# A change to a kernel

A Trainium2 kernel in raw Bass. Each change is traced through the code before it is run; then its result is given, and at the end why.

## The inputs

From the reference program:

~~~python
D_MODEL = 1024
BATCH = 1
SEQ = 256
DEPTH = 2
CTX_LEN = 256
GRID_W = 64
CONV_DIM = 512
CONV_K = 31
NA_HEADS = 8
HEAD_DIM = 64
NA_DIM = NA_HEADS * HEAD_DIM
NA_KH_MAX = 8
NA_KW = 16
ROPE_THETA = 10000.0
FFN_DIM = 2816
FFN_CONV_K = 3
N_BRANCH = 2
EPS = 1e-6
GLU_END = 2 * CONV_DIM
QKV_END = GLU_END + 3 * NA_DIM
IN_DIM = QKV_END + N_BRANCH * D_MODEL
N_MIXERS = 2
SB_HEADS = 16
SB_HEAD_DIM = D_MODEL // SB_HEADS
Q_BLOCK = 128
D_RNN = (D_MODEL * 5) // 4
LRU_BLOCKS = 10
LRU_BLOCK_W = D_RNN // LRU_BLOCKS
CONV_W = 4
LRU_C = 8.0
D_FF = ((8 * D_MODEL // 3 + 127) // 128) * 128
N_SUB = 3
MACARON_W = 0.5
N_SB_LAYERS = (DEPTH + 1) // 2
N_LRU_LAYERS = DEPTH // 2
_drawn_inputs = setup_inputs
def setup_inputs(seed=0):
    out = dict(first_inputs(seed))
    for name, value in second_inputs(seed + 1).items():
        if name != "x":
            out[name + "_2"] = value
    return out
def setup_inputs(seed=0):
    import zlib
    import numpy as np
    out = dict(_drawn_inputs(seed))
    spreads = {}
    factors = {'norm1_g': 8.0,
     'conv_dw_b': 6.096,
     'conv_ln_g': 8.0,
     'conv_ln_b': 8.0,
     'na_rpb': 8.0,
     'norm2_g': 5.443,
     'ffn_dw_b': 4.849,
     'lru_b_r_2': 7.524,
     'lru_b_i_2': 3.331,
     'final_norm_g_2': 2.803}
    for name, (base, spread) in spreads.items():
        noise = np.random.default_rng([zlib.crc32(name.encode()), seed]).standard_normal(out[name].shape)
        drawn = base * np.exp(spread * noise) if base else spread * noise
        out[name] = jnp.asarray(drawn.astype(out[name].dtype))
    for name, factor in factors.items():
        out[name] = (out[name] * factor).astype(out[name].dtype)
    return out
~~~

## The kernel

This version passes the check below. Parts that the changes do not touch are left out, as marked.

~~~python
from contextlib import ExitStack
from dataclasses import dataclass
import numpy as np
import concourse.bass as bass
from concourse import mybir
P = 128
D = 1024
T = 256
DC = D // P
GRID_W = 64
CONV_C, CONV_K = 4, 31
PAD = CONV_K // 2
UW = T + 2 * PAD + 2
HD = 64
NA_H, NA_C = 8, 4
SB_H = 16
FC = 22
FA = 12
RC = 10
SLAB = 16 * P
CONV_PIECES = 11
LN_AT = 6
HALF = SLAB // 2
EPS = 1e-6
# ... lines 25 to 31 stand in the diff
ALU = mybir.AluOpType
ACT = mybir.ActivationFunctionType
RADD = bass.bass_isa.ReduceOp.add
AXX = mybir.AxisListType.X
def param_columns():
    at, n = {}, 0
# ... lines 38 to 45 left out
        at[name] = (n, k)
        n += k
    return at, n
PCOL, NPARAM = param_columns()
TCOL = {"ident": (0, 128), "ones": (128, 128), "ntri": (256, 128), "nones": (384, 128), "cos": (512, 256),
# ... lines 51 to 54 left out
class Stage:
    kind: str
    src: tuple
# ... lines 58 to 65 stand in the diff
    x0: int = 0
    nxt: object = None
    norm_i: object = None
    after: object = None
def build(nc, a):
    plan = []
    def stage(kind, src, width, bodies, **kw):
        src = src if isinstance(src, tuple) else (src, src)
        width = width if isinstance(width, tuple) else (width, width)
        plan.append(("slabs", Stage(kind, src, width, bodies, **kw)))
    def norm(x, kind, l, v, need, dest="h"):
        plan.append(("norm", dict(x=x, kind=kind, l=l, v=v, need=need, dest=dest)))
# ... lines 78 to 99 stand in the diff
        for part in range(2):
            stage("down", a[f"w_dn{l}{f}{part}"], (FA, FC - FA)[part] * P, 4, kc=(FA, FC - FA)[part], mods=mods[1 + part],
                  arg=dict(x="x", kind="b", l=l, v=3 * sub + 2, need=base + 12, part=part, half=True))
# ... lines 103 to 121 stand in the diff
    plan.append(("lru", {}))
    stage("down", a["w_lout"], RC * P, 4, kc=RC,
          arg=dict(x="x", kind="b", l=1, v=5, need=2 * N_MOD_A + N_MOD_B + 24, part=2))
    ffn_b(1, 1, 2, (0, 0, 0))
    norm("x", "fb", 0, 0, 0, dest="y")
# ... lines 127 to 141 stand in the diff
                n_attn += 1
                n_bias += not s.arg["ctx"]
            if s.kind == "out":
                xn += 2 * n
            if s.kind == "down":
# ... lines 147 to 150 left out
        else:
# ... lines 152 to 155 left out
            if what == "norm":
# ... lines 157 to 159 left out
                s["fused"] = what1 == "slabs" and s1.kind in ("out", "down") and s1.arg["x"] == s["x"] and s1.kind
# ... lines 161 to 163 left out
                s["first_x"] = s["x"] == "x" and not had_x
                had_x = had_x or s["x"] == "x"
# ... lines 166 to 176 stand in the diff
            return ctx.enter_context(nc.sbuf_tensor(name, shape, dt))
        def sem(name):
            return ctx.enter_context(nc.semaphore(name))
        raw = sb("raw", [P, 2, SLAB])
        w_hi = sb("w_hi", [P, 2, SLAB], F32R)
        w_lo = sb("w_lo", [P, 2, SLAB], F32R)
        res = {"x": sb("x_res", [P, DC, T]), "ctx": sb("ctx_res", [P, DC, T])}
        h_hi = sb("h_hi", [P, DC, T], F32R)
        h_lo = sb("h_lo", [P, DC, T], F32R)
        e_at = -(-nc.sbuf_base // 32) * 32
        e_both = sb("e_both", [P, 2, FC, T], F32R)
# ... lines 188 to 194 stand in the diff
        tab = sb("tab", [P, NTAB])
        cols = sb("cols", [P, 4, 8])
        small = sb("small", [P, 8, RC])
        arena = sb("arena", [P, 11392])
        bias = sb("bias", [P, 2, 2, 256])
# ... lines 200 to 208 left out
        dst = {"q": view(0, NA_C, T), "k": view(1024, NA_C, T), "kc": view(3072, NA_C, T),
# ... lines 210 to 228 left out
        mod_first = [e_plain[:, e, DC * k:DC * (k + 1), :].rearrange("p a b -> p (a b)")
                     .rearrange("p (c k) -> p c k", c=2) for e in range(2) for k in range(2)] \
            + [view(9216, 2, D), modraw[:]]
        unused = res["x"][:, 0:4, :].rearrange("p a b -> p (a b)")
        pb = [ctx.enter_context(nc.psum_tensor(f"bank_pair{k}", [P, 2, 512], F32)) for k in range(2)]
        ps_t = ctx.enter_context(nc.psum_tensor("ps_t", [P, 2, 512], F32))
        ps_o = ctx.enter_context(nc.psum_tensor("ps_o", [P, 2, 512], F32))
        def pcol(name, k=0, n=1):
            at = PCOL[name][0] + k
            return par[:, at:at + n]
        def pview(name, k):
            at, n = PCOL[name]
            return par[:, at:at + n].rearrange("p (c k) -> p c k", k=k)
        def table(name):
            at, n = TCOL[name]
            return tab[:, at:at + n]
        raw_in = [sem("raw_in0"), sem("raw_in1")]
        hi_ready, lo_ready = sem("hi_ready"), sem("lo_ready")
# ... lines 247 to 253 stand in the diff
        dve_chain, act_chain = sem("dve_chain"), sem("act_chain")
        updated = sem("updated")
        sq_ready, sum_ready, ms_ready, std_ready = (sem(k) for k in ("sq_ready", "sum_ready", "ms_ready", "std_ready"))
        norm_ready, hn_hi, hn_lo = sem("norm_ready"), sem("hn_hi"), sem("hn_lo")
        norm_out = sem("norm_out")
        glu_sig, glu_mul = sem("glu_sig"), sem("glu_mul")
        q_copied, r_copied, q_roped, v_copied = (sem(k) for k in ("q_copied", "r_copied", "q_roped", "v_copied"))
        conv_tap = sem("conv_tap")
        ln_sum, ln_centred, ln_sq, ln_var, ln_ms, ln_std = (sem(f"ln_{k}") for k in
                                                            ("sum", "centred", "sq", "var", "ms", "std"))
        ln_scaled, ln_hi, ln_lo = sem("ln_scaled"), sem("ln_hi"), sem("ln_lo")
        bias_in = [sem("bias_in0"), sem("bias_in1")]
        att_s, att_max, att_exp, att_diag = sem("att_s"), sem("att_max"), sem("att_exp"), sem("att_diag")
        att_t, att_tc, att_o, att_hi, att_lo = (sem(f"att_{k}") for k in ("t", "tc", "o", "hi", "lo"))
        gate_copied = sem("gate_copied")
        gm_sig, gm_mul, gm_sum, gm_hi, gm_lo = (sem(f"gm_{k}") for k in ("sig", "mul", "sum", "hi", "lo"))
        up_lin, up_tap, up_silu, up_mul, up_hi, up_lo = (sem(f"up_{k}") for k in
                                                         ("lin", "tap", "silu", "mul", "hi", "lo"))
        upb_silu, upb_mul, upb_hi, upb_lo = (sem(f"upb_{k}") for k in ("silu", "mul", "hi", "lo"))
# ... lines 273 to 302 left out
        def wait_up(eng, s, value):
            if not isinstance(value, int) or value > 0:
                eng.wait_ge(s, value)
        @block.sync
        def _(sp):
            sp.dma_start(cact[:, 1, :], a["vectors"][:, D:2 * D]).then_inc(vec_in[1], 16)
            for k in range(6):
                sp.dma_start(mod_first[k], a["w_mod"][k].rearrange("p (c k) -> p c k", c=2)).then_inc(first_in[k], 16)
                if k == 0:
                    sp.dma_start(cact[:, 0, :], a["vectors"][:, 0:D]).then_inc(vec_in[0], 16)
                if k == 1:
                    sp.dma_start(res["ctx"][:], a["ctx"]).then_inc(setup_in[2], 16)
                if k == 3:
                    sp.dma_start(tab[:], a["tables"]).then_inc(setup_in[1], 16)
                    sp.dma_start(par[:], a["params"]).then_inc(setup_in[0], 16)
            def load(s, b, p):
                g = s.g0 + 2 * b + p
                wait_up(sp, lo_ready, 2 * g - 2)
# ... lines 321 to 328 stand in the diff
            load(first, 0, 1)
            for what, s in plan:
                if what == "norm" and s["kind"] == "fa":
                    sp.wait_ge(att_max, NA_H * n_attn)
                    sp.dma_start(masks, a["masks"]).then_inc(masks_in, 16)
# ... lines 334 to 340 left out
            if any(what == "norm" and s["dest"] == "y" for what, s in plan):
                for f in range(2):
                    sp.wait_ge(norm_out, DC + 4 * (f + 1))
                    sp.dma_start(a["y"][:, 4 * f:4 * f + 4, :], nsq[:, 4 * f:4 * f + 4, :]).then_inc(stored, 16)
                sp.wait_ge(stored, 32)
            else:
                sp.wait_ge(updated, xn)
                sp.dma_start(a["y"], res[a["cut_out"]][:]).then_inc(stored, 16)
# ... lines 349 to 389 stand in the diff
            def link(ins):
                chain[0] += 1
                ins.then_inc(act_chain, 1)
                act.wait_ge(act_chain, chain[0])
            def split_hi(nx, f):
                if nx is None:
# ... lines 396 to 398 left out
                if f == 0:
                    act.wait_ge(raw_in[p], 16 * (s.g0 // 2) + 16 + 16 * b)
# ... lines 401 to 417 stand in the diff
            act.wait_ge(setup_in[0], 16)
# ... lines 419 to 426 stand in the diff
                i, x = n["i"], res[n["x"]]
                if i == 0:
# ... lines 429 to 442 stand in the diff
                if n["dest"] == "h":
                    for k in range(DC):
# ... lines 445 to 447 left out
            def do_glu(s):
                def body(b, is_first, last):
                    for p in range(2):
                        g, e = s.g0 + 2 * b + p, s.e0 + 2 * b + p
                        prepare(split_hi, s, b, p, last)
# ... lines 453 to 459 stand in the diff
                def body(b, is_first, last):
                    for p in range(2):
# ... lines 462 to 465 left out
                        if r["rope"]:
                            wait_up(act, q_roped, e - 1)
                            o = scr[:, p, :, :]
                        else:
# ... lines 470 to 476 stand in the diff
                    for p in range(2):
                        g = s.g0 + 2 * b + p
                        j = 256 * (2 * b + p)
                        prepare(split_hi, s, b, p, last)
# ... lines 481 to 487 stand in the diff
            def do_gate(s):
                n = s.arg
                i, l, is_ctx = n["i"], n["l"], n["ctx"]
                a0, keys = NA_H * i, 256 if is_ctx else 512
# ... lines 492 to 495 left out
                for h in range(NA_H + 2):
                    if h < NA_H:
# ... lines 498 to 500 left out
                        for t in range(2):
                            ins = nc.scalar.activation(att_p[:, h % 2, t, 0:keys], att_p[:, h % 2, t, 0:keys], ACT.Exp,
                                                       bias=small[:, 4 + h % 2, t:t + 1],
                                                       accum_out=small[:, 6 + h % 2, t:t + 1])
                        ins.then_inc(att_exp, 1)
                    if 1 <= h <= NA_H:
# ... lines 507 to 511 left out
                        nc.scalar.activation(
                            att_pt[:, k % 2, 0:nk, :].rearrange("p k (t q) -> p t k q", t=2),
                            ps_t[:, :, 0:keys].rearrange("p t (k q) -> p t k q", q=P), ACT.Copy).then_inc(att_tc, 1)
                        act.wait_ge(half_done, 2 * (s.g0 + j) + 2)
                        nc.scalar.activation(gates[:, :, j, :], pb[j % 2][:, 0, :].rearrange("p (c t) -> p c t", c=2),
                                             ACT.Copy).then_inc(gate_copied, 1)
                    if h >= 2:
                        k = h - 2
                        r = HD * (k % 2)
# ... lines 521 to 528 stand in the diff
                            nc.scalar.activation(ln_y[:, 2 * k:2 * k + 2, :], cy[:, 2 * k:2 * k + 2, :], ACT.Square)\
# ... lines 530 to 533 left out
                for k in range(CONV_C):
                    act.wait_ge(ln_scaled, CONV_C * i + k + 1)
                    link(nc.scalar.activation(ln_y[:, k, :], cy[:, k, :], ACT.Silu, bias=pcol(f"ln_b{l}", k),
                                              scale=pcol(f"ln_g{l}", k)))
                    nc.scalar.activation(e_hi[:, k, :], ln_y[:, k, :], ACT.Copy).then_inc(ln_hi, 1)
# ... lines 539 to 541 left out
            def do_merge(s):
                def body(b, is_first, last):
                    for p in range(2):
                        prepare(split_hi, s, b, p, last)
                        for f in range(2):
# ... lines 547 to 553 stand in the diff
                n = 2 if s.kind == "out" else 1
                def body(b, is_first, last):
                    for p in range(2):
                        prepare(split_hi, s, b, p, last)
                        if s.norm_i is not None:
                            for q in range(n):
# ... lines 560 to 566 stand in the diff
                taps, fb = pview(f"ffn_w{l}", 3), pview(f"ffn_b{l}", 1)
                def step(b, p, last, has_tail):
# ... lines 569 to 571 left out
                    if has_tail:
                        act.wait_ge(up_tap, 4 * e)
                        nc.scalar.activation(scr[:, 1 - p, 1, :], scr[:, 1 - p, 1, :], ACT.Silu).then_inc(up_silu, 1)
                    act.wait_ge(half_done, 2 * g + 2)
                    wait_up(act, up_lo, e - 1)
                    nc.scalar.activation(scr[:, p, 0, :], pb[p][:, 0, 0:T], ACT.Identity,
                                         bias=fb[:, j, :], scale=taps[:, j, 1:2])
                    nc.scalar.activation(scr[:, p, 1, :], pb[p][:, 1, 0:T], ACT.Identity,
                                         bias=fb[:, FC + j, :], scale=taps[:, FC + j, 1:2]).then_inc(up_lin, 1)
                    if has_tail:
                        act.wait_ge(up_mul, e)
                        nc.scalar.activation(e_hi[:, j - 1, :], scr[:, 1 - p, 0, :], ACT.Copy).then_inc(up_hi, 1)
# ... lines 584 to 590 stand in the diff
                nc.scalar.activation(scr[:, 1, 1, :], scr[:, 1, 1, :], ACT.Silu).then_inc(up_silu, 1)
                act.wait_ge(up_mul, e)
                nc.scalar.activation(e_hi[:, FC - 1, :], scr[:, 1, 0, :], ACT.Copy).then_inc(up_hi, 1)
            def do_upb(s):
                def step(b, p, last, has_tail):
# ... lines 596 to 598 left out
                    if has_tail:
                        act.wait_ge(upb_mul, e)
                        nc.scalar.activation(e_hi[:, j - 1, :], scr[:, 1 - p, 1, :], ACT.Copy).then_inc(upb_hi, 1)
                    act.wait_ge(half_done, 2 * g + 2)
                    nc.scalar.activation(scr[:, p, 0, :], pb[p][:, 0, 0:T], ACT.Silu).then_inc(upb_silu, 1)
# ... lines 604 to 610 stand in the diff
            def do_stick(n):
                act.preload_act_table_set("natural_log_exp_and_others")
                for h in range(SB_H + 2):
                    if h < SB_H:
# ... lines 615 to 661 left out
            def do_lru(n):
                act.wait_ge(lru_gates, RC)
                for j in range(RC):
                    nc.scalar.activation(l_t[:, j, :], l_r[:, j, :], ACT.Tanh, scale=small[:, 2, j:j + 1])
                    ins = nc.scalar.activation(l_r[:, j, :], l_r[:, j, :], ACT.Exp, scale=small[:, 3, j:j + 1])
# ... lines 667 to 670 left out
                nc.scalar.activation(e_hi[:, 0:RC, :], l_gate, ACT.Copy).then_inc(lru_hi, 1)
# ... lines 672 to 678 left out
        def _(dve):
            chain = [0]
            def link(ins):
                chain[0] += 1
                ins.then_inc(dve_chain, 1)
                dve.wait_ge(dve_chain, chain[0])
            def split_lo(nx, f):
                if nx is None:
# ... lines 687 to 689 left out
                at = slice(HALF * f, HALF * f + w)
# ... lines 691 to 717 stand in the diff
            link(nc.vector.reciprocal(u_, v_))
# ... lines 719 to 731 left out
            def mod_vector(r, v, out, plus):
# ... lines 733 to 736 left out
                dve.wait_ge(mod_ctx_done if w else mod_done, 2 * r["need"])
# ... lines 738 to 778 left out
            def do_glu(s):
                pad_edges()
                def body(b, is_first, last):
                    for p in range(2):
                        j = 2 * b + p
                        prepare(split_lo, s, b, p, last)
# ... lines 785 to 791 stand in the diff
                l, k0, _ = piece
# ... lines 793 to 797 left out
                for n in range(n0, n1):
                    t, j = n // CONV_C, n % CONV_C
                    o, u = cy[:, j, :], u_pad[:, j, t:t + T]
                    if t == 0:
                        ins = nc.vector.tensor_scalar(o, u, w[:, j, 0:1], pcol(f"conv_b{l}", j), ALU.mult, ALU.add)
                    else:
                        dve.wait_ge(conv_tap, base + n - CONV_C + 1)
                        ins = nc.vector.scalar_tensor_tensor(out=o, in0=u, scalar=w[:, j, t:t + 1], in1=o,
                                                             op0=ALU.mult, op1=ALU.add)
                    ins.then_inc(conv_tap, 1)
            conv_i = [0]
            def do_q(s):
                r = s.arg
                def body(b, is_first, last):
                    for p in range(2):
                        j = 2 * (2 * b + p)
                        prepare(split_lo, s, b, p, last)
                        if r["rope"]:
                            dve.wait_ge(r_copied, s.e0 + 2 * b + p + 1)
                            q_in, q_sw, o = scr[:, p, :, :], scr2[:, p, :, :], dst[r["dst"]][:, j:j + 2, :]
# ... lines 818 to 820 left out
                            link(nc.vector.tensor_tensor(q_sw, q_sw, both("sin"), ALU.mult))
# ... lines 822 to 828 stand in the diff
                    for p in range(2):
# ... lines 830 to 836 stand in the diff
            def do_gate(s):
                n_ = s.arg
                i, l, is_ctx = n_["i"], n_["l"], n_["ctx"]
                a0, keys, width = NA_H * i, 256 if is_ctx else 512, CONV_C * P
                for h in range(NA_H + 2):
                    if h < NA_H:
                        dve.wait_ge(att_s, a0 + h + 1)
                        wait_up(dve, att_t, a0 + h - 1)
                        for t in range(2):
                            if not is_ctx:
                                if t == 0:
                                    dve.wait_ge(bias_in[h % 2], 16 * (NA_H // 2 * n_["n_bias"] + h // 2 + 1))
                                nc.vector.tensor_tensor(att_p[:, h % 2, t, 0:256], pb[t][:, 1, 0:256],
                                                        bias[:, h % 2, t, :], ALU.add)
                            ins = nc.vector.tensor_copy(att_p[:, h % 2, t, keys - 256:keys],
# ... lines 852 to 859 left out
                    if h < NA_H:
                        dve.wait_ge(att_exp, a0 + h + 1)
                        link(nc.vector.reciprocal(small[:, 6 + h % 2, 2:4], small[:, 6 + h % 2, 0:2]))
                        for t in range(2):
                            ins = nc.vector.tensor_scalar(diag[:, h % 2, t, :], table("ident"),
# ... lines 865 to 887 left out
                    if h == LN_AT + 2:
# ... lines 889 to 891 left out
                        for k in range(CONV_C):
# ... lines 893 to 899 stand in the diff
                        .then_inc(ln_lo, 1)
            def do_merge(s):
                def body(b, is_first, last):
                    for p in range(2):
# ... lines 904 to 916 left out
                        for f in range(2):
                            k = 2 * j + f
# ... lines 919 to 925 stand in the diff
                wait_up(dve, updated, x0)
# ... lines 927 to 929 left out
            def do_out(s):
# ... lines 931 to 933 left out
                def body(b, is_first, last):
                    for p in range(2):
# ... lines 936 to 938 left out
                        for q in range(2):
                            k = 2 * (2 * b + p) + q
# ... lines 941 to 947 stand in the diff
                x = res[r["x"]]
                if r["part"] != 1:
                    gate_columns(r, s.x0)
                gate = cols[:, 2, :].unsqueeze(2)
                def body(b, is_first, last):
                    for p in range(2):
# ... lines 954 to 956 left out
                        if r["part"] == 1:
                            dve.wait_ge(updated, s.x0 - 8 + j + 1)
# ... lines 959 to 965 stand in the diff
                def tail_mul(e, q):
# ... lines 967 to 973 left out
                def step(b, p, last, has_tail):
# ... lines 975 to 980 left out
                    for n, (q, left) in enumerate(((0, 1), (1, 1), (0, 0), (1, 0))):
# ... lines 982 to 985 left out
                        nc.vector.scalar_tensor_tensor(out=o, in0=i_, scalar=taps[:, FC * q + j, 0:1] if left else
                                                       taps[:, FC * q + j, 2:3], in1=o, op0=ALU.mult, op1=ALU.add)\
                            .then_inc(up_tap, 1)
                    if has_tail:
                        tail_lo(e, 1 - p, j - 1)
# ... lines 991 to 997 stand in the diff
            def do_upb(s):
# ... lines 999 to 1010 left out
                        .then_inc(upb_mul, 1)
# ... lines 1012 to 1018 stand in the diff
                dve.wait_ge(masks_in, 16)
                for h in range(SB_H + 2):
                    if 1 <= h <= SB_H:
# ... lines 1022 to 1041 left out
            def do_lin(s):
# ... lines 1043 to 1057 left out
                    if has_tail:
                        tail_lo(j - 1)
# ... lines 1060 to 1066 stand in the diff
                def body(b, is_first, last):
                    for p in range(2):
                        prepare(split_lo, s, b, p, last)
                sweep(dve, s, body)
            def do_lru(n):
# ... lines 1072 to 1078 left out
                for j in range(RC):
                    ins = nc.vector.tensor_tensor_scan(l_x[:, j, :], l_r[:, j, :], l_i[:, j, :], 0.0,
# ... lines 1081 to 1092 left out
        def _(pe):
# ... lines 1094 to 1110 left out
            def chunks(s, b, p, f):
                part = (s.arg or {}).get("part") if isinstance(s.arg, dict) else None
                if s.kind == "merge":
                    return [(e_hi[:, k, :], e_lo[:, k, :]) for k in range(DC)]
                if s.kind == "out":
                    at = 8 if s.arg["kind"] == "a" else 0
                    return [(e_hi[:, at + k, :], e_lo[:, at + k, :]) for k in range(DC)]
                if s.kind == "down":
                    at, n = FA if part == 1 else 0, s.kc // 2
# ... lines 1120 to 1123 left out
            def operands_ready(s, b, p, is_first):
# ... lines 1125 to 1132 left out
                if s.kind == "down" and p == 0 and is_first:
                    part = s.arg["part"]
# ... lines 1135 to 1156 left out
            def half(s, b, p, f, is_first):
                g = s.g0 + 2 * b + p
                pe.wait_ge(lo_ready, 2 * g + f + 1)
                if s.kind == "v":
                    for k in range(4 * f, 4 * f + 4):
                        for t in range(2):
                            x = [h[:, k, t * P:(t + 1) * P] for h in (h_hi, h_lo)]
                            w = [v[:, p, 256 * k:256 * (k + 1)] for v in (w_hi, w_lo)]
                            ins = mm3(pb[p][:, t, 0:256], x, w, k == 0, k == DC - 1)
                else:
                    xs = chunks(s, b, p, f)
                    n, one = len(xs), s.kind == "down"
                    for k, x in enumerate(xs):
# ... lines 1170 to 1179 left out
                        ins = mm3(o, (w_hi[:, p, c:c + P], w_lo[:, p, c:c + P]), x, start, stop)
# ... lines 1181 to 1315 left out
        at, n = TCOL[name]
# ... lines 1317 to 1348 left out
        at, n = PCOL[name]
# ... lines 1350 to 1383 left out
    vectors = np.concatenate([i["c"][0], i["c_ctx"], i["c_2"][0]])
# ... lines 1385 to 1414 left out
~~~

## The check

Each version is built for the chip and then run in the instruction-level simulator with its race detector on. The run must end, and the outputs must be finite and agree with the reference within bounds. A version can fail by a data race, a semaphore race, a deadlock, NaN or inf, wrong values, a read of memory that it has not written, or a refusal by the build. The simulator fills memory that was never written with NaN and refuses most reads of bytes that still belong to an earlier tile. The race detector takes semaphore waits and drains, with what follows from them, as order. Queue order serves between TensorE's matmuls and transposes, except in the row-tile case below; on another engine it does not order a compute instruction's write after an earlier compute instruction's read, whatever the distance. It also counts as data races, when nothing orders them, two engines on one PSUM bank and 32-partition quadrant, reads included; two matmuls from different row tiles of one tiling mode into one bank and quadrant; and two Pool instructions in which different Q7 cores both read or both write the same 16 partitions, the cores being counted from each operand's start partition. A wait on an engine's compute instruction covers its earlier compute instructions. Most reads of SBUF or PSUM bytes last written under another tensor's name are refused, padding included.

## Change 1, to the kernel above

~~~diff
--- before.py
+++ after.py
@@ -25,7 +25,7 @@
 N_MOD_A, N_MOD_B = 6 * D // 256, 9 * D // 256
 N_MOD = 2 * N_MOD_A + 2 * N_MOD_B
 N_FIRST = 8
-N_DOUBLE = N_MOD_A + 8
+N_DOUBLE = N_MOD_A + 9
 SERIES = 10
 F32 = mybir.dt.float32
 F32R = mybir.dt.float32r
@@ -58,8 +58,8 @@
     width: tuple
     bodies: int
     kc: int = 8
+    arg: object = None
     mods: int = 0
-    arg: object = None
     g0: int = 0
     m0: int = 0
     e0: int = 0
@@ -78,22 +78,23 @@
     def layer_a(l, x):
         dbl = l == 0 and x == "ctx"
         norm(x, "a", l, 0, l * N_MOD_A + 8)
-        stage("glu", a[f"w_glu{l}"], SLAB, 2, mods=1)
+        early = l == 0 and x == "ctx"
+        stage("glu", a[f"w_glu{l}"], SLAB, 2, mods=int(early))
         rope = x == "x"
         qk = "qr" if rope else "q"
-        stage(qk, a[f"w_q{l}"], SLAB, 1, mods=1, arg=dict(dst="q", rope=rope, scale=HD ** -0.5, conv=(l, 0, 2)))
-        stage(qk, a[f"w_k{l}"], SLAB, 1, mods=1, arg=dict(dst="k" if rope else "kc", rope=rope, scale=1.0, conv=(l, 2, 4)))
-        stage("v", a[f"w_v{l}"], SLAB, 1, mods=1, arg=dict(dst="v" if rope else "vc", conv=(l, 4, 6), heads=NA_H))
-        stage("gate", a[f"w_gate{l}"], SLAB, 4, mods=1, arg=dict(l=l, ctx=x == "ctx"))
-        stage("merge", a[f"w_merge{l}"], SLAB, 2, mods=1)
-        stage("out", a[f"w_out{l}"], SLAB, 2, mods=1 + l,
+        stage(qk, a[f"w_q{l}"], SLAB, 1, mods=int(early), arg=dict(dst="q", rope=rope, scale=HD ** -0.5, conv=(l, 0, 2)))
+        stage(qk, a[f"w_k{l}"], SLAB, 1, mods=int(early), arg=dict(dst="k" if rope else "kc", rope=rope, scale=1.0, conv=(l, 2, 4)))
+        stage("v", a[f"w_v{l}"], SLAB, 1, mods=int(early), arg=dict(dst="v" if rope else "vc", conv=(l, 4, 6), heads=NA_H))
+        stage("gate", a[f"w_gate{l}"], SLAB, 4, mods=int(early), arg=dict(l=l, ctx=x == "ctx"))
+        stage("merge", a[f"w_merge{l}"], SLAB, 2, mods=1 + early)
+        stage("out", a[f"w_out{l}"], SLAB, 2, mods=1 + (early or l == 1),
               arg=dict(x=x, kind="a", l=l, v=2, need=l * N_MOD_A + 12))
         norm(x, "a", l, 3, l * N_MOD_A + 20)
-        stage("upa", a[f"w_up{l}"], SLAB, FC // 2, mods=1, arg=dict(l=l))
+        stage("upa", a[f"w_up{l}"], SLAB, FC // 2, arg=dict(l=l))
         for part in range(2):
-            stage("down", a[f"w_down{l}{part}"], (FA, FC - FA)[part] * P, 4, kc=(FA, FC - FA)[part], mods=0 if dbl else 1,
+            stage("down", a[f"w_down{l}{part}"], (FA, FC - FA)[part] * P, 4, kc=(FA, FC - FA)[part], mods=1,
                   arg=dict(x=x, kind="a", l=l, v=5, need=(l + 1) * N_MOD_A, part=part))
-    def ffn_b(l, f, sub, mods):
+    def ffn_b(l, f, sub, mods=(1, 1, 1)):
         base = 2 * N_MOD_A + l * N_MOD_B + 12 * sub
         norm("x", "b", l, 3 * sub, base + 8)
         stage("upb", a[f"w_gu{l}{f}"], SLAB, FC // 2, mods=mods[0])
@@ -103,19 +104,19 @@
     layer_a(0, "ctx")
     layer_a(0, "x")
     norm("ctx", "a", 1, 0, N_MOD_A + 8)
-    stage("q", a["w_k1"], SLAB, 1, mods=1, arg=dict(dst="kc", rope=False, scale=1.0, conv=None))
-    stage("v", a["w_v1"], SLAB, 1, mods=2, arg=dict(dst="vc", conv=None, heads=NA_H))
+    stage("q", a["w_k1"], SLAB, 1, arg=dict(dst="kc", rope=False, scale=1.0, conv=None))
+    stage("v", a["w_v1"], SLAB, 1, arg=dict(dst="vc", conv=None, heads=NA_H))
     layer_a(1, "x")
     norm("x", "fa", 0, 0, 0, dest="x")
-    ffn_b(0, 0, 0, (1, 1, 1))
+    ffn_b(0, 0, 0)
     norm("x", "b", 0, 3, 2 * N_MOD_A + 20)
-    stage("q", a["w_sbq"], SLAB, 2, arg=dict(dst="sbq", rope=False, scale=HD ** -0.5, conv=None))
-    stage("q", a["w_sbk"], SLAB, 2, arg=dict(dst="sbk", rope=False, scale=1.0, conv=None))
-    stage("v", a["w_sbv"], SLAB, 2, arg=dict(dst="sbv", conv=None, heads=SB_H))
+    stage("q", a["w_sbq"], SLAB, 2, mods=1, arg=dict(dst="sbq", rope=False, scale=HD ** -0.5, conv=None))
+    stage("q", a["w_sbk"], SLAB, 2, mods=1, arg=dict(dst="sbk", rope=False, scale=1.0, conv=None))
+    stage("v", a["w_sbv"], SLAB, 2, mods=1, arg=dict(dst="sbv", conv=None, heads=SB_H))
     plan.append(("stick", {}))
-    stage("out", a["w_sbo"], SLAB, 2, arg=dict(x="x", kind="b", l=0, v=5, need=2 * N_MOD_A + 24))
-    ffn_b(0, 1, 2, (0, 0, 0))
-    ffn_b(1, 0, 0, (0, 0, 0))
+    stage("out", a["w_sbo"], SLAB, 2, mods=1, arg=dict(x="x", kind="b", l=0, v=5, need=2 * N_MOD_A + 24))
+    ffn_b(0, 1, 2)
+    ffn_b(1, 0, 0, (1, 1, 0))
     norm("x", "b", 1, 3, 2 * N_MOD_A + N_MOD_B + 20)
     stage("lin", a["w_lin"], SLAB, RC // 2)
     stage("lgate", a["w_lg"], 2 * P, RC // 2, kc=1)
@@ -127,15 +128,15 @@
     if a.get("cut"):
         plan = plan[:a["cut"]]
     g = xn = 0
+    n_out, last_entry, n_attn = 0, None, 0
     m = N_FIRST
-    n_out, last_entry, n_attn = 0, None, 0
     of_kind, seen, before, n_h, n_bias, had_x = {}, {}, None, 0, 0, False
     for what, s in plan:
         if what == "slabs":
             s.g0, s.m0, s.e0, s.x0 = g, m, of_kind.get(s.kind, 0), xn
+            m += s.mods * s.bodies
             n = 2 * s.bodies
             g += n
-            m += s.mods * s.bodies
             of_kind[s.kind] = s.e0 + n
             if s.kind == "gate":
                 s.arg.update(i=n_attn, n_bias=n_bias, had=dict(of_kind))
@@ -166,11 +167,9 @@
         if what == "slabs" and last_entry and last_entry[0] == "norm":
             s.after = last_entry[1]
         last_entry = (what, s)
-    n_mod = m
-    print("n_mod", n_mod)
     if "debug" in a:
         a["debug"].extend(plan)
-    assert n_mod <= N_MOD
+    assert m == N_MOD or "debug" in a, m
     first = next(s for what, s in plan if what == "slabs")
     with ExitStack() as ctx:
         def sb(name, shape, dt=F32):
@@ -188,7 +187,6 @@
         e_hi, e_lo = e_both[:, 0], e_both[:, 1]
         e_plain = nc.alloc_sbuf_tensor_at("e_plain", [P, 2, FC, T], F32, offset=e_at)
         modraw = sb("modraw", [P, 2, D])
-        modprod = sb("modprod", [P, 2, D])
         cact = sb("cact", [P, 2, D])
         modcol = sb("modcol", [P, 2, 2 * N_MOD])
         par = sb("par", [P, NPARAM])
@@ -247,7 +245,7 @@
         half_done = sem("half_done")
         setup_in = [sem(f"setup_in{k}") for k in range(4)]
         first_in = [sem(f"first_in{k}") for k in range(N_FIRST)]
-        mod_in, mod_mul = [sem("mod_in0"), sem("mod_in1")], sem("mod_mul")
+        mod_in = [sem("mod_in0"), sem("mod_in1")]
         mod_done, mod_ctx_done = sem("mod_done"), sem("mod_ctx_done")
         vec_in = [sem(f"vec_in{k}") for k in range(3)]
         c_ready, masks_in = sem("c_ready"), sem("masks_in")
@@ -321,8 +319,7 @@
                 j = 2 * b + p
                 sp.dma_start(raw[:, p, 0:s.width[p]], s.src[p][j]).then_inc(raw_in[p], 16)
             for k in (6, 7):
-                sp.wait_ge(mod_mul, 2 * (k - 5))
-                sp.wait_ge(mod_ctx_done, 2 * (k - 5))
+                sp.wait_ge(mod_done, 2 * (k - 5))
                 sp.dma_start(mod_first[k - 6], a["w_mod"][k].rearrange("p (c k) -> p c k", c=2))\
                   .then_inc(first_in[k], 16)
             load(first, 0, 0)
@@ -349,41 +346,20 @@
                 sp.wait_ge(stored, 16)
         @block.gpsimd
         def _(pool):
-            def multiply(m, c, tile, vec):
-                wait_up(pool, mod_done, 2 * m + c - 1)
-                nc.gpsimd.tensor_tensor(modprod[:, c, :], tile[:, c, :], cact[:, vec, :], ALU.mult).then_inc(mod_mul, 1)
-            def load_mod(m, c, double):
-                pool.wait_ge(mod_mul, 2 * m - 1 + c)
-                if double:
-                    pool.wait_ge(mod_ctx_done, 2 * m - 1 + c)
+            def load_mod(m, c, used):
+                pool.wait_ge(mod_done, used)
                 nc.gpsimd.dma_start(modraw[:, c, :], a["w_mod"][m, :, D * c:D * (c + 1)]).then_inc(mod_in[c], 16)
-            pool.wait_ge(c_ready, 2)
-            for m in range(N_FIRST):
-                pool.wait_ge(first_in[m], 16)
+            for c in range(2):
+                load_mod(N_FIRST, c, 2 * 5 + c + 1)
+            with pool.Fori(N_FIRST + 1, N_DOUBLE) as m:
                 for c in range(2):
-                    multiply(m, c, mod_first[m % 6], 0)
-            for c in range(2):
-                load_mod(N_FIRST, c, True)
-            def steps(m0, m1, vec, double):
-                if m1 > m0:
-                    with pool.Fori(m0, m1) as m:
-                        for c in range(2):
-                            pool.wait_ge(mod_in[c], 16 * (m - N_FIRST + 1))
-                            multiply(m, c, modraw, vec)
-                            load_mod(m + 1, c, double)
-            top = n_mod - 1
-            steps(N_FIRST, min(N_DOUBLE, top), 0, True)
-            if top > N_DOUBLE:
-                pool.wait_ge(mod_ctx_done, 2 * N_DOUBLE)
-                nc.gpsimd.dma_start(res["x"][:], a["x"]).then_inc(setup_in[3], 16)
-                nc.gpsimd.dma_start(cact[:, 1, :], a["vectors"][:, 2 * D:3 * D]).then_inc(vec_in[2], 16)
-            steps(N_DOUBLE, min(2 * N_MOD_A, top), 0, False)
-            if top > 2 * N_MOD_A:
-                pool.wait_ge(c_ready, 4)
-                steps(2 * N_MOD_A, top, 1, False)
-            for c in range(2):
-                pool.wait_ge(mod_in[c], 16 * (top - N_FIRST + 1))
-                multiply(top, c, modraw, 1 if top >= 2 * N_MOD_A else 0)
+                    load_mod(m, c, 2 * m - 1 + c)
+            pool.wait_ge(mod_ctx_done, 2 * N_DOUBLE)
+            nc.gpsimd.dma_start(res["x"][:], a["x"]).then_inc(setup_in[3], 16)
+            nc.gpsimd.dma_start(cact[:, 1, :], a["vectors"][:, 2 * D:3 * D]).then_inc(vec_in[2], 16)
+            with pool.Fori(N_DOUBLE, N_MOD) as m:
+                for c in range(2):
+                    load_mod(m, c, 2 * m - 1 + c)
         @block.scalar
         def _(act):
             chain = [0]
@@ -401,17 +377,6 @@
                 wait_up(act, half_done, 2 * g - 3 + f)
                 nc.scalar.activation(w_hi[:, p, HALF * f:HALF * f + w], raw[:, p, w * f:w * (f + 1)], ACT.Copy)\
                     .then_inc(hi_ready, 1)
-            def sum_products(m):
-                for c in range(2):
-                    act.wait_ge(mod_mul, 2 * m + c + 1)
-                    nc.scalar.activation(modprod[:, c, :], modprod[:, c, :], ACT.Copy,
-                                         accum_out=modcol[:, 0, bass.ds(2 * m + c, 1)]).then_inc(mod_done, 1)
-            def mods(s, b):
-                if s is first and b == 0:
-                    for m in range(4, N_FIRST):
-                        sum_products(m)
-                for q in range(s.mods):
-                    sum_products(s.m0 + s.mods * b + q)
             for v in (1, 0):
                 act.wait_ge(vec_in[v], 16)
                 nc.scalar.activation(cact[:, v, :], cact[:, v, :], ACT.Silu).then_inc(c_ready, 1)
@@ -419,8 +384,6 @@
             lam = pcol("lru_lam", 0, RC)
             link(nc.scalar.activation(small[:, 0, :], lam, ACT.Abs))
             nc.scalar.activation(small[:, 1, :], small[:, 0, :], ACT.Exp, scale=-1.0).then_inc(c_ready, 1)
-            for m in range(4):
-                sum_products(m)
             for g, f in ((0, 0), (0, 1), (1, 0)):
                 split_hi((first, 0, g), f)
             def do_norm(n):
@@ -429,14 +392,15 @@
                     act.wait_ge(setup_in[2], 16)
                 if n["first_x"]:
                     act.wait_ge(setup_in[3], 16)
-                    act.wait_ge(vec_in[2], 16)
-                    nc.scalar.activation(cact[:, 1, :], cact[:, 1, :], ACT.Silu).then_inc(c_ready, 1)
                 if not n["fused"]:
                     wait_up(act, updated, n["x0"])
                     wait_up(act, hn_lo, DC * n["ih"])
                     wait_up(act, norm_out, DC * n["outs"])
                     for k in range(DC):
                         nc.scalar.activation(nsq[:, k, :], x[:, k, :], ACT.Square).then_inc(sq_ready, 1)
+                if n["x"] == "x" and n["kind"] == "a" and (n["l"], n["v"]) == (0, 3):
+                    act.wait_ge(vec_in[2], 16)
+                    nc.scalar.activation(cact[:, 1, :], cact[:, 1, :], ACT.Silu).then_inc(c_ready, 1)
                 act.preload_act_table_set("sqrt_and_others")
                 act.wait_ge(ms_ready, i + 1)
                 nc.scalar.activation(nrm[:, 1, :], nrm[:, 0, :], ACT.Sqrt).then_inc(std_ready, 1)
@@ -453,7 +417,6 @@
                         act.wait_ge(half_done, 2 * g + 2)
                         wait_up(act, glu_mul, e - 1)
                         nc.scalar.activation(scr[:, p, 0, :], pb[p][:, 1, 0:T], ACT.Sigmoid).then_inc(glu_sig, 1)
-                    mods(s, b)
                 sweep(act, s, body)
             def do_q(s):
                 r = s.arg
@@ -470,7 +433,6 @@
                             o = dst[r["dst"]][:, j:j + 2, :]
                         nc.scalar.activation(o, pb[p][:, :, 0:T], ACT.Copy, scale=r["scale"])\
                             .then_inc(r_copied if r["rope"] else q_copied, 1)
-                    mods(s, b)
                 sweep(act, s, body)
             def do_v(s):
                 def body(b, is_first, last):
@@ -481,7 +443,6 @@
                         act.wait_ge(half_done, 2 * g + 2)
                         nc.scalar.activation(dst[s.arg["dst"]][:, :, j:j + 256], pb[p][:, :, 0:T], ACT.Copy)\
                             .then_inc(v_copied, 1)
-                    mods(s, b)
                 sweep(act, s, body)
             def load_bias(l, hd):
                 nc.scalar.dma_start(bias[:, hd % 2, :, :], a["rel_bias"][l, hd]).then_inc(bias_in[hd % 2], 16)
@@ -521,8 +482,6 @@
                         act.wait_ge(att_o, a0 + k + 1)
                         nc.scalar.activation(e_hi[r:r + HD, CONV_C + k // 2, :], ps_o[r:r + HD, k % 2, 0:T],
                                              ACT.Copy).then_inc(att_hi, 1)
-                    if h >= 2 and h % 2 == 0:
-                        mods(s, h // 2 - 1)
                     if h == LN_AT:
                         for k in range(2):
                             act.wait_ge(ln_centred, 2 * i + k + 1)
@@ -547,7 +506,6 @@
                             k = 2 * (2 * b + p) + f
                             act.wait_ge(gm_sum, 2 * s.e0 + k + 1)
                             nc.scalar.activation(e_hi[:, 8 + k, :], scr2[:, 0, f, :], ACT.Copy).then_inc(gm_hi, 1)
-                    mods(s, b)
                 sweep(act, s, body)
             def do_residual(s):
                 x = res[s.arg["x"]]
@@ -560,7 +518,6 @@
                                 k = n * (2 * b + p) + q
                                 act.wait_ge(updated, s.x0 + k + 1)
                                 nc.scalar.activation(nsq[:, k, :], x[:, k, :], ACT.Square).then_inc(sq_ready, 1)
-                    mods(s, b)
                 sweep(act, s, body)
             def do_upa(s):
                 l = s.arg["l"]
@@ -584,7 +541,6 @@
                 def body(b, is_first, last):
                     step(b, 0, last, not is_first)
                     step(b, 1, last, True)
-                    mods(s, b)
                 sweep(act, s, body)
                 e = s.e0 + FC
                 act.wait_ge(up_tap, 4 * e)
@@ -604,7 +560,6 @@
                 def body(b, is_first, last):
                     step(b, 0, last, not is_first)
                     step(b, 1, last, True)
-                    mods(s, b)
                 sweep(act, s, body)
                 act.wait_ge(upb_mul, s.e0 + FC)
                 nc.scalar.activation(e_hi[:, FC - 1, :], scr[:, 1, 1, :], ACT.Copy).then_inc(upb_hi, 1)
@@ -691,27 +646,39 @@
                 dve.wait_ge(hi_ready, 2 * g + f + 1)
                 nc.vector.tensor_tensor(w_lo[:, p, at], raw[:, p, w * f:w * (f + 1)], w_hi[:, p, at].bitcast(F32),
                                         ALU.subtract).then_inc(lo_ready, 1)
-            def mod_ctx(m, tile, arrived):
+            def columns(m, tile, v, vec, in_place, arrived=None):
+                done = (mod_done, mod_ctx_done)[v]
                 for c in range(2):
                     if arrived is not None:
                         dve.wait_ge(mod_in[c], arrived)
-                    wait_up(dve, mod_ctx_done, 2 * m + c)
-                    ins = nc.vector.scalar_tensor_tensor(out=unused, in0=tile[:, c, :], scalar=1.0, in1=cact[:, 1, :],
-                                                         op0=ALU.mult, op1=ALU.mult,
-                                                         accum_out=modcol[:, 1, bass.ds(2 * m + c, 1)])
-                    ins.then_inc(mod_ctx_done, 1)
-            def mods(s, b):
-                for q in range(s.mods):
-                    if s.m0 + q < N_DOUBLE:
-                        m = s.m0 + s.mods * b + q
-                        mod_ctx(m, modraw, 16 * (m - N_FIRST + 1))
+                    if not in_place:
+                        wait_up(dve, done, 2 * m + c)
+                    nc.vector.scalar_tensor_tensor(out=tile[:, c, :] if in_place else unused, in0=tile[:, c, :],
+                                                   scalar=1.0, in1=cact[:, vec, :], op0=ALU.mult, op1=ALU.mult,
+                                                   accum_out=modcol[:, v, bass.ds(2 * m + c, 1)]).then_inc(done, 1)
+            def mods(s, b, p):
+                if s is first:
+                    for m in range(2 + 3 * b, 5 + 3 * b) if p else ():
+                        columns(m, mod_first[m % 6], 0, 0, True)
+                if s.mods == 2 or (s.mods == 1 and p == 1):
+                    k = p if s.mods == 2 else 0
+                    m = s.m0 + s.mods * b + k
+                    at = m if isinstance(m, int) else s.m0
+                    if at < N_DOUBLE:
+                        columns(m, modraw, 1, 1, False, 16 * (m - N_FIRST + 1))
+                    if at >= 2 * N_MOD_A:
+                        dve.wait_ge(c_ready, 4)
+                    columns(m, modraw, 0, int(at >= 2 * N_MOD_A), True, 16 * (m - N_FIRST + 1))
             def pad_edges():
                 link(nc.vector.memset(u_pad[:, :, 0:PAD], 0.0))
                 link(nc.vector.memset(u_pad[:, :, PAD + T:UW], 0.0))
             dve.wait_ge(c_ready, 1)
             for m in range(N_FIRST):
                 dve.wait_ge(first_in[m], 16)
-                mod_ctx(m, mod_first[m % 6], None)
+                columns(m, mod_first[m % 6], 1, 1, False)
+                if m < 2:
+                    dve.wait_ge(c_ready, 2)
+                    columns(m, mod_first[m % 6], 0, 0, True)
             dve.wait_ge(c_ready, 3)
             e_, u_, v_, p_ = small[:, 1, :], small[:, 2, :], small[:, 3, :], small[:, 0, :]
             link(nc.vector.tensor_scalar(v_, e_, 2.0, None, ALU.add))
@@ -785,7 +752,7 @@
                         dve.wait_ge(glu_sig, s.e0 + j + 1)
                         nc.vector.tensor_tensor(u_pad[:, j, PAD:PAD + T], pb[p][:, 0, 0:T], scr[:, p, 0, :], ALU.mult)\
                             .then_inc(glu_mul, 1)
-                    mods(s, b)
+                        mods(s, b, p)
                 sweep(dve, s, body)
             conv_n = CONV_C * CONV_K
             def conv_piece(piece, i):
@@ -822,7 +789,7 @@
                             nc.vector.tensor_tensor(o, o, q_sw, ALU.add).then_inc(q_roped, 1)
                         if r["conv"]:
                             conv_piece((r["conv"][0], r["conv"][1] + p, 0), conv_i[0])
-                    mods(s, b)
+                        mods(s, b, p)
                 sweep(dve, s, body)
             def do_v(s):
                 def body(b, is_first, last):
@@ -830,7 +797,7 @@
                         prepare(split_lo, s, b, p, last)
                         if s.arg["conv"]:
                             conv_piece((s.arg["conv"][0], s.arg["conv"][1] + p, 0), conv_i[0])
-                    mods(s, b)
+                        mods(s, b, p)
                 sweep(dve, s, body)
                 if s.arg["conv"]:
                     conv_i[0] += 1
@@ -893,7 +860,7 @@
                             nc.vector.tensor_tensor(cy[:, k, :], cy[:, k, :], ln_r[:, 3, :], ALU.mult)\
                                 .then_inc(ln_scaled, 1)
                     if h % 2 == 0 and h >= 2:
-                        mods(s, h // 2 - 1)
+                        mods(s, h // 2 - 1, 1)
                 for k in range(CONV_C):
                     dve.wait_ge(ln_hi, CONV_C * i + k + 1)
                     nc.vector.tensor_tensor(e_lo[:, k, :], ln_y[:, k, :], e_hi[:, k, :].bitcast(F32), ALU.subtract)\
@@ -919,7 +886,7 @@
                             dve.wait_ge(gm_hi, 2 * s.e0 + k + 1)
                             nc.vector.tensor_tensor(e_lo[:, 8 + k, :], scr2[:, 0, f, :], e_hi[:, 8 + k, :].bitcast(F32),
                                                     ALU.subtract).then_inc(gm_lo, 1)
-                    mods(s, b)
+                        mods(s, b, p)
                 sweep(dve, s, body)
             def gate_columns(r, x0):
                 half = r.get("half")
@@ -941,7 +908,7 @@
                             nc.vector.scalar_tensor_tensor(out=x[:, k, :], in0=pb[p][:, q, 0:T],
                                                            scalar=cols[:, 2, k:k + 1], in1=x[:, k, :],
                                                            op0=ALU.mult, op1=ALU.add).then_inc(updated, 1)
-                    mods(s, b)
+                        mods(s, b, p)
                 sweep(dve, s, body)
             def do_down(s):
                 r = s.arg
@@ -959,7 +926,7 @@
                         nc.vector.scalar_tensor_tensor(out=x[:, j, :], in0=pb[p][:, 0, 0:T], scalar=gate[:, j, :],
                                                        in1=x[:, j, :], op0=ALU.mult, op1=ALU.add)\
                             .then_inc(updated, 1)
-                    mods(s, b)
+                        mods(s, b, p)
                 sweep(dve, s, body)
             def do_upa(s):
                 taps = pview(f"ffn_w{s.arg['l']}", 3)
@@ -991,7 +958,7 @@
                 def body(b, is_first, last):
                     step(b, 0, last, not is_first)
                     step(b, 1, last, True)
-                    mods(s, b)
+                    mods(s, b, 1)
                 sweep(dve, s, body)
                 tail_mul(s.e0 + FC, 1)
                 tail_lo(s.e0 + FC, 1, FC - 1)
@@ -1012,7 +979,7 @@
                 def body(b, is_first, last):
                     step(b, 0, last, not is_first)
                     step(b, 1, last, True)
-                    mods(s, b)
+                    mods(s, b, 1)
                 sweep(dve, s, body)
                 tail_lo(s.e0 + FC, 1, FC - 1)
             def do_stick(n):
@@ -1060,7 +1027,6 @@
                 def body(b, is_first, last):
                     step(b, 0, last, not is_first)
                     step(b, 1, last, True)
-                    mods(s, b)
                 sweep(dve, s, body)
                 tail_lo(RC - 1)
             def do_lgate(s):
~~~

### Trace

1. Hunks in order.
 - `N_DOUBLE` goes 32 → 33. In `Stage`, `arg` and `mods` swap places.
 - The plan's `mods=` counts change. `n_mod` is replaced by `assert m == N_MOD`.
 - `modprod` and `mod_mul` go. SP waits on `mod_done` for k = 6, 7.
 - Pool now only issues DMAs to `modraw`, `res["x"]` and `cact[:, 1]`.
 - ACT loses `sum_products` and `mods`. Its second Silu of `cact[:, 1]` moves to the norm with x, l=0, v=3.
 - DVE gains `columns`, which writes `unused` or the tile in place, `modcol`, and `mod_done` or `mod_ctx_done`. `mods(s, b, p)` is called from the DVE bodies.

2. Does the assertion hold? N_MOD_A = 24, N_MOD_B = 36, N_MOD = 120, and m starts at 8.
 - ctx layer: glu 2, q 1, k 1, v 1, gate 4, merge 2·2, out 2·2, down 4+4 = 25, so m = 33 = `N_DOUBLE`.
 - x layer 0: merge 2, out 2, down 8, so 45. The layer 1 ctx k and v add 0.
 - x layer 1: merge 2, out 4, down 8, so 59.
 - `ffn_b(0,0,0)`: 11+8, so 78. q, k, v of the second model: 6, so 84. out: 86.
 - `ffn_b(0,1,2)`: 105. `ffn_b(1,0,0)` with (1,1,0): 11+4, so 120. The rest is 0. The assertion holds. `Stage` is called with keywords, so the field swap is harmless.

3. Is any column read before it is made? `mod_vector` waits for 2·need.
 - ctx: needs 8, 12, 20 and 24 against 8, 21, 25 and 25 made. The layer 1 ctx norm needs 32 against 33.
 - x layer 1: 32 against 45, 36 against 47, 44 against 51, 48 against 51.
 - First b FFN: 56 against 59, 60 against 70. Then 68 against 78, 72 against 84, 80 against 86, 84 against 97.
 - `ffn_b(1,0,0)`: 92 against 105, 96 against 116. The last ones, 104, 108, 116 and 120, have 105 or more, the last three 120. No wait stands ahead of its producer.

4. Start-up. DVE at m=0 runs two ctx ops, waits `c_ready` 2 (ACT's two Silus, fed only by SP's DMAs), then two in-place ops, so `mod_done` = 2. m=1 gives 4. SP's waits for k=6 (2) and k=7 (4) are then met, and DVE's `first_in[6]` and `[7]` follow. An in-place increment on DVE comes after the ctx reads of that tile, and a wait on an instruction covers the earlier ones, so dropping the `mod_ctx_done` wait leaves the reload ordered.

5. The first stage. glu has 2 bodies. At b=0, p=1, m = 2, 3, 4; at b=1, p=1, m = 5, 6, 7. That is six tiles: mod_first 2, 3, 4, 5, 0, 1. `sweep` is left out, but the old `b == 0` test already treated b as a number there. Pool's `load_mod(8, c, 11 + c)` waits for m=5, the last user of `modraw`. Exact.

6. Pool's loops. Trip m=9 waits `mod_done` 17 and 18, which are c=0 and c=1 of m=8. A middle trip, m=20, waits 39 and 40. m=32 waits 63 and 64. Then `mod_ctx_done` 66 covers m = 0..32, all writers of `unused` (inside `res["x"]`) and all ctx readers of `cact[:, 1]`. The last trip, m=119, waits 237 and 238. Each half has one DMA in flight per semaphore, and DVE waits 16·(m−7). The counts agree.

7. Second vector. m=48 falls in the layer 1 out stage: m0=47 and mods=2, so b=0, p=1. That stage has two bodies, so `at` should be the number itself. `c_ready` 4 comes from the earlier x norm (l=0, v=3), after `vec_in[2]`. DVE therefore does not wait for something later. Stages with looped bodies do not straddle 33 or 48: the ctx downs cover 25..32, the layer 0 x downs 37..44.

8. Do the early tiles survive longer now? Tile 4 is `view(9216, 2, D)` in the arena and is read after glu has written `u_pad` for p=0 and p=1. The views' offsets are left out. In the old code Pool's read of tile 4 had no wait ordering it against DVE's `pad_edges` or b=0 glu writes, yet that version passed, which speaks against an overlap. Tiles 2 and 3 lie in `e_plain[:, 1]`. The printed e writes start in gate, after further DVE work. The layout cannot be settled beyond that.

9. In-place hazards on DVE. ctx c=0 reads tile half 0, and ctx c=1 waits 2m+1, which covers it. ctx c=1 reads half 1, and then the in-place op for c=1 writes half 1 with no wait on `mod_ctx_done` 2m+2 between. Taken literally, a write after an earlier read on DVE is not ordered by its queue. This is the sharpest suspicion, and it occurs at m=0, 1 and 8..32.

10. Testing step 9. The writer also reads exactly those bytes itself, element for element. The unchanged `do_lru` has the same shape on ACT: `activation(l_t[:, j, :], l_r[:, j, :], ACT.Tanh...)` and directly after it `activation(l_r[:, j, :], l_r[:, j, :], ACT.Exp...)`, with no wait between, in a version the detector accepted. That is evidence, not proof. The Trainium skill's VectorE page says the next op does not start until the pipe empties, unless it is one that is not held, which starts earlier, and warns that this gives no data visibility for a read after a write; here no read follows such a write. The suspicion stays open but weakened.

11. Other same-engine pairs. Writes to `unused` are chained by `wait_up(dve, done, 2 * m + c)`. In-place ops write distinct tiles or a freshly loaded one. `modcol` columns are distinct. `scalar_tensor_tensor` with both fp32 SBUF inputs starting at partition 0 is legal. Removing `modprod` frees space.

12. Weighing. Counts, needs and loads all line up, and no deadlock or wrong column shows. The riskiest access is the in-place write of half 1 behind the ctx read of it; no printed wait closes it, only the accepted `l_r` pair supports it. The forecast is a pass, with a data race as the main alternative.

Verdict before the run: it passes the check (chance of passing: 66 in 100).

### Result

The version deadlocked.

~~~text
DeadlockException: Deadlock detected!
simulate(): machine quiescent with 40 timeline(s) still parked — deadlock:
  core 0 I-12458: parked on SemWait { wait: SyncWait { sync_type: semaphore, id: 103, ant_name: Some("lo_ready"), wait_mode: sem_ge_imm, wait_value: Some(8), wait_reg: None }, receive_overhead_ns: 29 }
  core 0 I-12475
~~~

## Why change 1 failed

Another version passed the same check. Against the failing version:

~~~diff
--- before.py
+++ after.py
@@ -657,8 +657,8 @@
                                                    scalar=1.0, in1=cact[:, vec, :], op0=ALU.mult, op1=ALU.mult,
                                                    accum_out=modcol[:, v, bass.ds(2 * m + c, 1)]).then_inc(done, 1)
             def mods(s, b, p):
-                if s is first:
-                    for m in range(2 + 3 * b, 5 + 3 * b) if p else ():
+                if s is first and b == 0:
+                    for m in range(2 + 3 * p, 5 + 3 * p):
                         columns(m, mod_first[m % 6], 0, 0, True)
                 if s.mods == 2 or (s.mods == 1 and p == 1):
                     k = p if s.mods == 2 else 0
~~~

The Vector engine and Pool wait on each other inside the first `glu` stage, which has `mods=1`, two bodies and `m0 = 8`.

- After start-up `mod_done` is 4, from m = 0 and 1.
- At b=0, p=1 the failing `range(2 + 3 * b, 5 + 3 * b) if p` runs m = 2, 3, 4, giving 10.
- The same call then passes `s.mods == 1 and p == 1` and runs `columns(8, modraw, 1, 1, False, 16)`, which stops at `dve.wait_ge(mod_in[c], arrived)`.
- The first to raise `mod_in` is Pool's `load_mod(N_FIRST, c, 2 * 5 + c + 1)`, ahead of Pool's loops. It needs `mod_done` 11, the first half of m=5, and m=5 was placed at b=1, behind the stopped instruction.

The message does not name this pair. It shows a wait for `lo_ready` 8. Two printed waits have that value: `half` for the second half of g=3 on TensorE, and SP's `load` for g=5 (`2 * g - 2`). The message does not say which it is; both are starved once the Vector engine stops splitting.

The repair, `if s is first and b == 0` with `range(2 + 3 * p, 5 + 3 * p)`, does m = 2, 3, 4 at p=0 and 5, 6, 7 at p=1. `mod_done` is 16 before the wait for m=8. This is a cure. The deciding rule comes from the code: a wait blocks every later instruction of its engine. The Trainium skill's page on debugging hangs lists an unsatisfiable set of semaphore waits as a cause of hangs, so a chip would hang too (not run).

The trace in hindsight. Step 5 had both halves of the fault. It listed "At b=0, p=1, m = 2, 3, 4; at b=1, p=1, m = 5, 6, 7" and the Pool wait for m=5, then closed with "Exact". It checked which tile the wait protects, and assumed that the wait is met before the Vector engine needs the load. It never ran the second half of `mods` for that call, where b=0, p=1 gives m=8 from `modraw`. The printed `mods`, `columns` and `load_mod` show 10 against 11.

Step 12's "no deadlock" fell with it. Step 6 balanced loads and counts from m=9 on without asking whether m=8 could arrive. Step 3 is loose at the end: it gives need 104 only "105 or more", though 120 are made by then.

The suspicion of steps 9 and 10, the in-place write of half 1 behind the ctx read, also stands in the passing version. The check accepted it there, which settles nothing about a chip.

To carry over. When work moves between engines and one buffer is both a start-up tile and the streaming slot, list the consumer's calls in issue order. Check that the count releasing the first streamed load is reached before the consumer's first wait for that load.
